# A change to a kernel

A Trainium2 kernel in raw Bass. Each change is traced through the code before it is run; then its result is given, and at the end why.

## The inputs

From the reference program:

~~~python
D_MODEL = 1024
BATCH = 1
SEQ = 128
DEPTH = 1
DEC_BATCH = 1
DEC_SEQ = 512
PAST_LEN = 128
GRID_W = 64
N_HEADS = 8
N_KV_HEADS = 2
GROUP = N_HEADS // N_KV_HEADS
HEAD_DIM = 64
ATTN_WIDTH = N_HEADS * HEAD_DIM
KV_WIDTH = N_KV_HEADS * HEAD_DIM
WINDOW = 128
BLOCK = 128
ROPE_THETA = 10000.0
AXIS_DIM = HEAD_DIM // 2
AXIS_FREQS = AXIS_DIM // 2
CONV_CH = D_MODEL - ATTN_WIDTH
CONV_K = 31
CONV_PAD = CONV_K // 2
IN_WIDTH = ATTN_WIDTH + 2 * KV_WIDTH + 2 * CONV_CH
MIX_WIDTH = ATTN_WIDTH + CONV_CH
N_KEYS = 128
N_EXPERTS = N_KEYS * N_KEYS
PEER_HEADS = 8
PEER_QDIM = 256
PEER_HALF = PEER_QDIM // 2
PEER_TOPK = 16
PEER_TOKEN_BLOCK = 128
EPS = 1e-6
kernel_name = "hybrid_dit_swa_conformer_peer_step"
_drawn_inputs = setup_inputs
def setup_inputs(seed: int = 0) -> dict:
    key = jax.random.key(seed)
    ks = jax.random.split(key, 24)
    f = jnp.float32
    n = lambda k, shape, s: jax.random.normal(k, shape, f) * s
    return {
        "x_prompt": n(ks[0], (BATCH, SEQ, D_MODEL), 1.0),
        "x_sample": n(ks[1], (DEC_BATCH, DEC_SEQ, D_MODEL), 1.0),
        "cache_k": n(ks[2], (DEC_BATCH, DEPTH, PAST_LEN, N_KV_HEADS, HEAD_DIM), 1.0),
        "cache_v": n(ks[3], (DEC_BATCH, DEPTH, PAST_LEN, N_KV_HEADS, HEAD_DIM), 1.0),
        "c": n(ks[4], (DEC_BATCH, D_MODEL), 1.0),
        "c_ctx": n(ks[5], (D_MODEL,), 1.0),
        "norm1": 1.0 + n(ks[6], (DEPTH, D_MODEL), 0.01),
        "norm2": 1.0 + n(ks[7], (DEPTH, D_MODEL), 0.01),
        "w_ada": n(ks[8], (DEPTH, D_MODEL, 6 * D_MODEL), 0.5 * D_MODEL ** -0.5),
        "b_ada": n(ks[9], (DEPTH, 6 * D_MODEL), 0.02),
        "w_in": n(ks[10], (DEPTH, D_MODEL, IN_WIDTH), D_MODEL ** -0.5),
        "w_out": n(ks[11], (DEPTH, MIX_WIDTH, D_MODEL), MIX_WIDTH ** -0.5),
        "q_norm": 1.0 + n(ks[12], (DEPTH, HEAD_DIM), 0.01),
        "k_norm": 1.0 + n(ks[13], (DEPTH, HEAD_DIM), 0.01),
        "attn_sink": n(ks[14], (DEPTH, N_HEADS), 0.5),
        "conv_dw": n(ks[15], (DEPTH, CONV_K, CONV_CH), CONV_K ** -0.5),
        "conv_dw_b": n(ks[16], (DEPTH, CONV_CH), 0.02),
        "conv_ln_g": 1.0 + n(ks[17], (DEPTH, CONV_CH), 0.01),
        "conv_ln_b": n(ks[18], (DEPTH, CONV_CH), 0.02),
        "conv_pw": n(ks[19], (DEPTH, CONV_CH, CONV_CH), CONV_CH ** -0.5),
        "peer_wq": n(ks[20], (DEPTH, D_MODEL, PEER_HEADS * PEER_QDIM), D_MODEL ** -0.5),
        "peer_keys": n(ks[21], (DEPTH, PEER_HEADS, 2, N_KEYS, PEER_HALF), PEER_HALF ** -0.5),
        "peer_u": n(ks[22], (DEPTH, N_EXPERTS, D_MODEL), D_MODEL ** -0.5),
        "peer_v": n(ks[23], (DEPTH, N_EXPERTS, D_MODEL), 1.0),
    }
def setup_inputs(seed=0):
    import zlib
    import numpy as np
    out = dict(_drawn_inputs(seed))
    spreads = {}
    factors = {'cache_k': 3.197,
     'cache_v': 11.356,
     'norm1': 5.718,
     'norm2': 11.131,
     'q_norm': 8.0,
     'k_norm': 5.518,
     'attn_sink': 8.0,
     'conv_dw_b': 4.348,
     'conv_ln_g': 36.58,
     'conv_ln_b': 17.754}
    for name, (base, spread) in spreads.items():
        noise = np.random.default_rng([zlib.crc32(name.encode()), seed]).standard_normal(out[name].shape)
        drawn = base * np.exp(spread * noise) if base else spread * noise
        out[name] = __import__('jax').numpy.asarray(drawn.astype(out[name].dtype))
    for name, factor in factors.items():
        out[name] = (out[name] * factor).astype(out[name].dtype)
    return out
~~~

## The kernel

This version passes the check below. Parts that the changes do not touch are left out, as marked.

~~~python
from contextlib import ExitStack
import concourse.bass as bass
from concourse import mybir
F32 = mybir.dt.float32
F32R = mybir.dt.float32r
BF16 = mybir.dt.bfloat16
U32 = mybir.dt.uint32
ACT = mybir.ActivationFunctionType
ALU = mybir.AluOpType
AX_X = mybir.AxisListType.X
P = 128
D = 1024
DC = D // P
T_L, T_P = 512, 128
N = T_L + T_P
TILES = N // P
TP = TILES - 1
ORDER = (4, 3, 2, 1, 0)
N_GATHER = 2
N_DENSE = TILES - N_GATHER
ND = N_DENSE * P
HEADS, KV, HD = 8, 2, 64
QC = HEADS * HD // P
QK = QC + 1
CC = 4
TAPS, PAD = 31, 15
NY = T_L + PAD + T_P
YP = T_L + PAD
PH = 8
SB = 2 * PH
TOP = 16
SLOTS = PH * TOP
KEYS = 128
EPS = 1e-6
SCALE = HD ** -0.5
MASKED = -1e30
RUNS = [(0, 1, 16), (1, 1, 8), (2, 1, 5), (3, 1, 4), (4, 1, 3), (5, 3, 2), (8, 8, 1)]
CAND = sum(n * w for _, n, w in RUNS)
RING = 4
N_ADA1, N_IN, N_ADA2, N_PW, N_OUT, N_WQ, N_ADA3 = 16, 14, 24, 4, 8, 16, 8
S_ADA1, S_IN, S_PW, S_OUT, S_WQ, S_ADA3, S_END = 0, 16, 54, 58, 66, 82, 90
ADA_G = 4
N_MID = N_ADA2 // ADA_G
ADA_H = ADA_G // 2
N_HALF = N_ADA2 // ADA_H
IN_KINDS = [("a", 0), ("g", 0), ("a", 1), ("g", 1), ("a", 2), ("g", 2), ("k", 0), ("q", 1), ("q", 2), ("q", 3), ("q", 4), ("a", 3), ("g", 3), ("v", 0)]
B_QK = IN_KINDS.index(("q", 4))
B_LAST = IN_KINDS.index(("g", 3))
def in_block(b):
    return S_IN + b + ADA_H * min(b, N_HALF)
def half_block(i):
    return in_block(i) + 1
V_NORM1, V_NORM2, V_BADA, V_COND, V_QG, V_KG, V_CW, V_CB, V_LG, V_LB, V_SINK = 0, 8, 16, 64, 80, 81, 82, 206, 210, 214, 218
V_END = V_SINK + HEADS
C_ID, C_SEL, C_ROT, C_MASK, C_IOTA, C_SUM, C_SPREAD, C_COS, C_SIN, C_END = 0, 128, 130, 258, 898, 1026, 1076, 1716, 2228, 2740
COLS = 32
M_SH1, M_SC1, M_G1, M_SH2, M_SC2, M_G2 = (8 * i for i in range(6))
GSTEPS = SLOTS // 16
NUMBER_STEPS = 2 + len(RUNS)
HEAD_STEPS = 2 * 5 * TILES + len(RUNS) + 5 * TILES + 2
GR = 4
GB = 16
JB = 8
STEPS = KEYS // JB
TG = 32
NG = ND // TG
QUAD = 4
# ... lines 68 to 80 left out
UNITS = attention_units()
N_UNITS = len(UNITS)
TAP_UNITS = 6
TAP_OPS = TAPS + 1
def build(nc, x_in, wblk, vecs, consts, kctx, vctx, keys, table, ublk, vtab, y_out, o_k, o_v):
    ctx = ExitStack()
    with ctx:
        def sb(name, shape, dt=F32):
            return ctx.enter_context(nc.sbuf_tensor(name, shape, dt))
        def sem(name):
            return ctx.enter_context(nc.semaphore(name))
# ... lines 92 to 95 left out
        mod = sb("mod", [P, 48, 2])
# ... lines 97 to 112 left out
        slab = sb("slab", [P, 38400])
        def view(c0, *shape):
            n = 1
            for k in shape:
                n *= k
            flat = slab[:, c0:c0 + n]
            names = "abcd"[:len(shape)]
            if len(shape) == 1:
                return flat
            return flat.rearrange(f"p ({' '.join(names)}) -> p {' '.join(names)}", **dict(zip(names, shape)))
        h = view(0, DC, N)
        ring = view(5120, RING, DC, P)
# ... lines 125 to 127 left out
        GLW = PAD + T_L + PAD + T_P + PAD
# ... lines 129 to 133 left out
        mix = view(28016, DC, N)
# ... lines 135 to 153 left out
        count = view(19248, CAND * TOP // 2).bitcast(BF16).rearrange("p (n k) -> p n k", n=CAND)
        accs = (view(9216, 2, D), view(23552, 2, D))
        e1u, e2u = (view(33792 + n, ND).bitcast(U32) for n in (0, ND))
        gnT, away = view(34560, ND), view(34944, 4, KEYS)
        hot_a, hot_b = view(15360, 4, 4, P), view(17408, 4, 4, P)
        gbuf = view(19456, 2, KEYS, TG)
        uraw, vraw = view(5120, 2, 2, DC, P), view(19456, 2, 2, D)
        rows = view(11264, GR, 2 * D)
        gin = view(33792, 2, NG, QUAD * TG)
        wgt = view(36864, 4, ND)
        slab_at = nc.lookup_mloc(slab).addr
        def split(name, c0, shape):
            return nc.alloc_sbuf_tensor_at(name, shape, F32R, offset=slab_at + 4 * c0)
        whi, uhi, vhi = split("whi", 0, [P, 2, ND]), split("uhi", 768, [P, 2, DC, P]), split("vhi", 3072, [P, 2, D])
        ulo, vlo, wlo = split("ulo", 5120, [P, 4, DC, P]), split("vlo", 19456, [P, 4, D]), split("wlo", 36864, [P, 4, ND])
        hhi, hlo = split("hhi", 27648, [P, DC, ND]), split("hlo", 30720, [P, DC, ND])
        g_dram = nc.dram_tensor("g_dram", [KEYS // QUAD, P, NG, QUAD * TG], F32).ap()
        psum = ctx.enter_context(nc.psum_tensor("psum", [P, 8, 512], F32))
        def bank(b, n=1):
            return psum[:, b:b + n, :].rearrange("p a n -> p (a n)")
        ld_vec = sem("ld_vec"); ld_x = sem("ld_x"); ld_con = sem("ld_con"); ld_sel = sem("ld_sel"); ld_key = sem("ld_key"); cond_zero = sem("cond_zero"); ones_set = sem("ones_set"); cond_set = sem("cond_set")
        mod_set = sem("mod_set"); row_copied = sem("row_copied"); ada_tp = sem("ada_tp"); blk_done = sem("blk_done")
        squares = sem("squares"); sums = sem("sums"); sums_read = sem("sums_read"); inverse = sem("inverse"); root = sem("root"); piled = sem("piled")
        scaled = sem("scaled"); h_ready = sem("h_ready"); lin_act = sem("lin_act"); lin_dve = sem("lin_dve"); spread = sem("spread")
        znorm = sem("znorm"); rd_set = sem("rd_set"); rot_done = sem("rot_done"); rot_read = sem("rot_read"); qk_ready = sem("qk_ready"); sc_done = sem("sc_done")
        sc_read = sem("sc_read"); mx_ready = sem("mx_ready"); ex_done = sem("ex_done"); p_ready = sem("p_ready"); tp_done = sem("tp_done")
        tp_read = sem("tp_read"); pv_done = sem("pv_done"); attn_ready = sem("attn_ready"); conv_step = sem("conv_step")
        centred = sem("centred"); yscaled = sem("yscaled"); y_ready = sem("y_ready"); sk_done = sem("sk_done"); sk_read = sem("sk_read")
        shifted = sem("shifted"); exped = sem("exped"); picked = sem("picked"); found = sem("found"); looked = sem("looked")
        ranked = sem("ranked"); folded = sem("folded"); number_step = sem("number_step"); valued = sem("valued"); h2_tp = sem("h2_tp")
        h2_tok = sem("h2_tok"); dve_step = sem("dve_step"); topk_step = sem("topk_step"); paced = sem("paced")
        paced_pool = sem("paced_pool"); by_slot = sem("by_slot"); slot_number = sem("slot_number"); slot_set = sem("slot_set"); tried = sem("tried"); dense_looked = sem("dense_looked"); halves_set = sem("halves_set")
        hot_a_set = sem("hot_a_set"); hot_b_set = sem("hot_b_set"); hot_c_set = sem("hot_c_set"); away_set = sem("away_set")
        g_made = sem("g_made"); g_first = sem("g_first"); g_laid = sem("g_laid"); hsplit = sem("hsplit"); uhi_set = sem("uhi_set"); ulo_set = sem("ulo_set")
        vhi_set = sem("vhi_set"); vlo_set = sem("vlo_set"); act_done = sem("act_done"); gel_set = sem("gel_set"); w_set = sem("w_set")
        whi_set = sem("whi_set"); wlo_set = sem("wlo_set"); out_done = sem("out_done"); row_used = sem("row_used")
        ix_copied = sem("ix_copied"); dots = sem("dots"); gelued = sem("gelued"); coef = sem("coef"); acc_set = sem("acc_set")
        summed = sem("summed"); evacuated = sem("evacuated"); fin_tp = sem("fin_tp"); fin_read = sem("fin_read"); stored = sem("stored")
        kv_stored = sem("kv_stored")
        lead_in = [sem(f"lead_in{i}") for i in range(N_ADA1)]
        ring_in = [sem(f"ring_in{i}") for i in range(RING)]
        u_in, v_in, g_in, g_out = ([sem(f"{n}{i}") for i in range(2)] for n in ("u_in", "v_in", "g_in", "g_out"))
        row_in = [sem(f"row_in{i}") for i in range(GR)]
        block = ctx.enter_context(nc.Block())
        def V(col, n=1):
            return vec[:, col:col + n]
        ident = con[:, C_ID:C_ID + P]
        lin, stat = (bank(0, 2), bank(2, 2)), bank(4, 2)
        def g_group(b):
            per = P // TG
            return ORDER[N_GATHER + b // per] * per + b % per
        def token_of(b):
            return g_group(b * 4 // TG) * TG + b * 4 % TG
        def hot_a_split(b):
            return 1 if b % 4 == 3 else 2
        def final_src(k):
            return accs[k][:, 0, :] if k < N_GATHER else rows[:, k - N_GATHER, 0:D]
        @block.sync
        def _(sp):
            def load(blk, n):
                def one(j, i=None):
                    at = blk + j
                    src = wblk[at] if i is None else wblk[bass.ds(i * RING + at, 1)].rearrange("a p c n -> (a p) c n")
                    sp.wait_ge(blk_done, at - RING + 1 if i is None else i * RING + (at - RING + 1))
                    sp.dma_start(ring[:, at % RING], src).then_inc(ring_in[at % RING], 16)
                whole = n // RING
                with sp.Fori(0, whole) as i:
                    for j in range(RING):
                        one(j, i)
                for j in range(whole * RING, n):
                    one(j)
# ... lines 225 to 230 left out
            for j in range(RING):
                sp.wait_ge(blk_done, j + 1)
                sp.dma_start(ring[:, j], wblk[S_IN + j]).then_inc(ring_in[j], 16)
            for dst, src in ((con[:, C_ROT:], consts[:, C_ROT:]), (kc, kctx), (vc, vctx)):
                sp.dma_start(dst, src).then_inc(ld_con, 16)
            load(S_IN + RING, S_OUT - S_IN - RING)
            sp.dma_start(keyT, keys).then_inc(ld_key, 16)
            load(S_OUT, S_END - S_OUT)
            vv = vtab.rearrange("(i j two) n -> j i (two n)", i=KEYS, two=2)
            def u_pair(b, r):
                sp.dma_start(uraw[:, b].rearrange("p two c n -> p (two c n)"), ublk[r].rearrange("a p n -> (a p) n")).then_inc(u_in[b], 16)
            def v_pair(b, r):
                sp.dma_start(vraw[:, b].rearrange("p two n -> p (two n)"), vv[r].rearrange("a i n -> (a i) n")).then_inc(v_in[b], 16)
            def weights_quad(b, r):
                sp.dma_start(gin[:, b].rearrange("p g m -> p (g m)"), g_dram[r].rearrange("a i g m -> (a i) (g m)")).then_inc(g_in[b], 16)
            def load_quad(q_, odd, last=False):
                sp.wait_ge(act_done, 4 * q_ - 2)
                u_pair(0, bass.ds(2 * q_, 1))
                sp.wait_ge(out_done, 4 * q_ - 2)
                v_pair(0, bass.ds(2 * q_, 1))
                sp.wait_ge(act_done, 4 * q_)
                u_pair(1, bass.ds(2 * q_ + 1, 1))
                if not last:
                    sp.wait_ge(w_set, 4 * q_)
                    weights_quad(1 - odd, bass.ds(q_ + 1, 1))
                sp.wait_ge(out_done, 4 * q_)
                v_pair(1, bass.ds(2 * q_ + 1, 1))
            def group_out(b, q0, q1, done):
                sp.dma_start(g_dram[q0:q1, :, g_group(b), :].rearrange("q i m -> i q m"),
                             gbuf[:, b % 2].rearrange("p k t -> p (k t)").rearrange("p (q m) -> p q m", m=QUAD * TG)[:, q0:q1, :]).then_inc(done, 16)
            quads = KEYS // QUAD
            sp.wait_ge(blk_done, S_END)
            for b in range(2):
                u_pair(b, slice(b, b + 1))
# ... lines 265 to 288 left out
        def _(pe):
            def weights(seq, i=None):
                if seq < N_ADA1:
                    pe.wait_ge(lead_in[seq], 16)
                    return lead[seq]
                n = 16 * ((seq - N_ADA1) // RING + 1)
                pe.wait_ge(ring_in[seq % RING], n if i is None else i * 16 + n)
                return ring[:, seq % RING]
            def ada(seq, b, j0=0, j1=ADA_G):
                for j in range(j0, j1):
                    w = weights(seq + j - j0)
                    for c in range(DC):
                        at = COLS * (c % 4)
                        last = pe.matmul(psum[at:at + COLS, b, j * P:(j + 1) * P], scond[:, c, :], w[:, c, :], start=(c < 4), stop=(c >= DC - 4))
                    last.then_inc(blk_done, 1)
            def ada_turn(rows_, b, g):
                for j in range(ADA_G):
                    col = 2 * (ADA_G * g + j)
                    last = pe.matmul(psum[:, b, col:col + 2], rows_[:, j * P:(j + 1) * P], con[:, C_SEL:C_SEL + 2], start=True, stop=True)
                return last
            def both(dst, w, src, l0, p0, start, stop):
                pe.matmul(dst[:, 0:512], w, src[:, l0:l0 + T_L], start=start, stop=stop)
                return pe.matmul(dst[:, 512:N], w, src[:, p0:p0 + T_P], start=start, stop=stop)
            def column_sum(src, chunks, k):
                if k:
                    pe.wait_ge(sums_read, k)
                for c in range(chunks):
                    last = both(stat, ones[:], src[:, c, :], 0, T_L, c == 0, c == chunks - 1)
                last.then_inc(sums, 1)
            def linear(dst, w, src, chunks=DC, p0=T_L, fresh=None):
                for c in range(chunks):
                    if fresh is not None:
                        pe.wait_ge(h_ready, fresh + c + 1)
                    last = both(dst, w[:, c, :], src[:, c, :], 0, p0, c == 0, c == chunks - 1)
                last.then_inc(blk_done, 1)
# ... lines 324 to 337 left out
            def spread_root(c):
                pe.wait_ge(sums_read, 2) if c < 1 else pe.wait_ge(znorm, c)
                both(stat, con[0:2 * QK, C_SPREAD + P * c:C_SPREAD + P * (c + 1)], rq[0:2 * QK, :], 0, T_L, True, True).then_inc(spread, 1)
            def rotate(c):
                pe.wait_ge(znorm, c + 1)
                if c:
                    pe.wait_ge(rot_read, c)
                pe.matmul(psum[:, 6, :], con[:, C_ROT:C_ROT + P], z[:, c, 0:T_L], start=True, stop=True).then_inc(rot_done, 1)
            def root_sums():
                pe.wait_ge(ld_con, 48)
                pe.wait_ge(lin_act, B_QK + 1)
                pe.wait_ge(sums_read, 1)
                for c in range(QK):
                    last = both(stat[0:2 * QK], con[:, C_SUM + 10 * c:C_SUM + 10 * c + 10], zsq[:, c, :], 0, T_L, c == 0, c == QK - 1)
                last.then_inc(sums, 1)
            for b, (kind, _) in enumerate(IN_KINDS):
                if b >= 2:
                    pe.wait_ge(lin_act, b - 1)
                w = weights(in_block(b))
                if kind == "v":
                    for t in range(TILES):
                        for c in range(DC):
                            last = pe.matmul(lin[b % 2][:, t * P:(t + 1) * P], h[:, c, t * P:(t + 1) * P], w[:, c, :],
                                             start=(c == 0), stop=(c == DC - 1))
                    last.then_inc(blk_done, 1)
                elif b == B_LAST:
                    pe.wait_ge(root, 2)
                    spread_root(0)
                    pe.wait_ge(mod_set, N_MID)
                    for c in range(DC):
                        last = both(lin[b % 2], w[:, c, :], h[:, c, :], 0, T_L, c == 0, c == DC - 1)
                        if c == DC - 1:
                            last.then_inc(blk_done, 1)
                        if c % 2:
                            spread_root(c // 2 + 1)
# ... lines 373 to 401 left out
            def turned(un):
                nk = UNITS[un][4]
                pe.wait_ge(rd_set, un + 1)
                for j in range(4):
                    k = 4 * un + j
                    if k >= 2:
                        pe.wait_ge(tp_read, k - 1)
                    for b in range(nk):
                        last = pe.matmul(psum[:, 2 * (k % 2), b * P:(b + 1) * P], sm[un % 3][:, j, b * P:(b + 1) * P], diag[:, un % 2, j, :],
                                         start=True, stop=True)
                    last.then_inc(tp_done, 1)
            def values(un):
                t, pair, spans, _, nk = UNITS[un]
                pe.wait_ge(tp_read, 4 * un + 4)
                if un >= 2:
                    pe.wait_ge(attn_ready, un - 1)
                kb = 0
                for at, own, t0, m in spans:
# ... lines 420 to 426 left out
                last.then_inc(pv_done, 1)
            def conv_sum(src):
                for c in range(CC):
                    pe.matmul(psum[:, 4, :], ones[:], src[:, c, 0:512], start=(c == 0), stop=(c == CC - 1))
                    last = pe.matmul(psum[:, 5, 0:NY - 512], ones[:], src[:, c, 512:NY], start=(c == 0), stop=(c == CC - 1))
                last.then_inc(sums, 1)
            pe.wait_ge(znorm, QK)
            pe.wait_ge(rot_read, QK)
            pe.wait_ge(mod_set, 1 + N_MID)
            pe.wait_ge(lin_act, N_IN)
            for un in range(2):
                if un == 1:
                    pe.wait_ge(qk_ready, QK)
                score(un)
            for un in range(N_UNITS):
                if un + 2 < N_UNITS:
                    score(un + 2)
                if un == N_UNITS - 2:
                    pe.wait_ge(conv_step, CC * TAP_OPS)
                    pe.wait_ge(sc_read, 4 * N_UNITS)
                    conv_sum(y)
                turned(un)
                if un == N_UNITS - 1:
                    pe.wait_ge(sums_read, 3)
                    pe.wait_ge(squares, 2)
                    conv_sum(view(0, CC, NY))
                if un:
                    values(un - 1)
            values(N_UNITS - 1)
            pe.wait_ge(y_ready, CC)
            pe.wait_ge(attn_ready, N_UNITS)
            for b in range(N_PW):
                if b >= 2:
                    pe.wait_ge(lin_act, N_IN + b - 1)
                linear(lin[b % 2], weights(S_PW + b), y, CC, YP)
            pe.wait_ge(lin_act, N_IN + N_PW)
            def out_blocks(i, first):
                for j in range(RING):
                    pe.wait_ge(lin_dve, max(j - 1, 0) + 1 if first else i * RING + j)
                    linear(lin[j % 2], weights(S_OUT + j, None if first else i), mix)
            pe.wait_ge(mod_set, 1 + N_MID)
            out_blocks(0, True)
            with pe.Fori(1, N_OUT // RING) as i:
                out_blocks(i, False)
            pe.wait_ge(piled, DC - 2)
            both(stat, ones[:], h[:, 0, :], 0, T_L, True, False)
            pe.wait_ge(squares, 2 + DC)
            both(stat, ones[:], h[:, DC - 1, :], 0, T_L, False, True).then_inc(sums, 1)
            pe.wait_ge(lin_dve, N_OUT + 1)
            def key_scores(b, i=None):
                at = b % RING
                pe.wait_ge(lin_act, N_IN + N_PW + b + 1 if i is None else i * RING + (N_IN + N_PW + b + 1))
                if i is None:
                    if b >= 2:
                        pe.wait_ge(sk_read, b - 1)
                else:
                    pe.wait_ge(sk_read, i * RING + (b - 1))
                kt = keyT[:, b, :] if i is None else keyT[:, bass.ds(i * RING + b, 1), :].rearrange("p a n -> p (a n)")
                for k, t in enumerate(ORDER):
                    b0 = 4 + 2 * (b % 2) + k // 4
                    last = pe.matmul(psum[:, b0, (k % 4) * P:(k % 4 + 1) * P], q[:, at, t * P:(t + 1) * P], kt, start=True, stop=True)
                last.then_inc(sk_done, 1)
            def query_blocks(i, first):
                for j in range(RING):
                    pe.wait_ge(lin_act, N_IN + N_PW + max(j - 1, 0) if first else i * RING + (N_IN + N_PW + j - 1))
                    linear(lin[j % 2], weights(S_WQ + j, None if first else i), h, fresh=DC if first and j == 0 else None)
                    if first and j < 2:
                        key_scores(j)
                    elif not first or j > 2:
                        key_scores(j - 1, None if first else i)
# ... lines 497 to 501 left out
            for k in range(N_GATHER):
                t = ORDER[k]
                for half in range(2):
                    for c in range(4):
                        last = pe.transpose(psum[:, 2 * k + half, c * P:(c + 1) * P], h[:, 4 * half + c, t * P:(t + 1) * P], ident)
                    last.then_inc(h2_tp, 1)
            pe.wait_ge(sk_read, SB)
            for g in range(N_ADA3 // ADA_G):
# ... lines 510 to 541 left out
            def activations(n, jj):
                b = jj % 2
                pe.wait_ge(uhi_set, n + 1)
                pe.wait_ge(ulo_set, n + 1)
                pe.wait_ge(gel_set, n - 1)
                m_ = 0
                for c in range(DC):
                    for w, m in ((uhi[:, b], hhi), (uhi[:, b], hlo), (ulo[:, jj % 4], hhi)):
                        last = pe.matmul(psum[:, b, 0:ND], w[:, c, :], m[:, c, :], start=(m_ == 0), stop=(m_ == 3 * DC - 1))
                        m_ += 1
                last.then_inc(act_done, 1)
            def outputs(n, jj, start, stop):
                b, r = jj % 2, jj % 4
                for s_ in (whi_set, wlo_set, vhi_set, vlo_set):
                    pe.wait_ge(s_, n + 1)
                for t in range(N_DENSE):
                    part = slice(t * P, (t + 1) * P)
                    for half in range(2):
                        cols = slice(512 * half, 512 * (half + 1))
                        for k, (w, m) in enumerate(((whi[:, b], vhi[:, b]), (whi[:, b], vlo[:, r]), (wlo[:, r], vhi[:, b]))):
                            last = pe.matmul(psum[:, 2 + 2 * t + half, :], w[:, part], m[:, cols], start=start and k == 0, stop=stop and k == 2)
                last.then_inc(out_done, 1)
# ... lines 564 to 586 left out
        def _(act):
            def add_shift(half, col):
                for c in range(DC):
                    act.wait_ge(scaled, DC * half + c + 1)
                    act.activation(h[:, c, 0:T_L], h[:, c, 0:T_L], ACT.Identity, bias=mod[:, col + c, 0:1])
                    act.activation(h[:, c, T_L:N], h[:, c, T_L:N], ACT.Identity, bias=mod[:, col + c, 1:2]).then_inc(h_ready, 1)
            act.wait_ge(ld_vec, 16)
            act.wait_ge(cond_zero, 1)
            act.activation(scond[:, :, 0:2], V(V_COND, 2 * DC).rearrange("p (c k) -> p c k", k=2), ACT.Silu).then_inc(cond_set, 1)
            act.wait_ge(ld_x, 16)
            act.activation(h, x[:], ACT.Square).then_inc(squares, 1)
            def copy_rows(done, dst, b):
                act.wait_ge(blk_done, done)
                act.copy(dst, psum[:, b, :]).then_inc(row_copied, 1)
            groups1 = N_ADA1 // ADA_G
            for g in range(groups1):
# ... lines 603 to 607 left out
            for b, (kind, c) in enumerate(IN_KINDS):
                act.wait_ge(blk_done, in_block(b) + 1)
                src = lin[b % 2][:, 0:N]
                if kind == "v":
                    act.copy(vtok.rearrange("p t n -> p (t n)"), src).then_inc(lin_act, 1)
                elif kind in "kq":
                    act.copy(z[:, c, :], src)
                    act.activation(zsq[:, c, :], src, ACT.Square).then_inc(lin_act, 1)
                else:
                    left, right, func = (ga, gap, ACT.Copy) if kind == "a" else (gg, ggp, ACT.Sigmoid)
                    act.activation(left[:, c, :], src[:, 0:T_L], func)
                    act.activation(right[:, c, :], src[:, T_L:N], func).then_inc(lin_act, 1)
                g = b // 2
                if b % 2 and b < N_HALF:
# ... lines 622 to 631 left out
            def exps(un):
                b, nk = un % 3, UNITS[un][4]
                act.wait_ge(mx_ready, un + 1)
                for j in range(4):
                    act.activation(sm[b][:, j, 0:nk * P], sm[b][:, j, 0:nk * P], ACT.Exp, bias=nm[:, b, j:j + 1], accum_out=rs[:, b, j:j + 1])
                act.activation(es[:, b, :], sd[:, b, :], ACT.Exp).then_inc(ex_done, 1)
            def lay(un):
                nk = UNITS[un][4]
                if un >= 2:
                    act.wait_ge(pv_done, un - 1)
                for j in range(4):
                    k, at = 4 * un + j, 2 * (j % 2) + j // 2
                    act.wait_ge(tp_done, k + 1)
                    act.copy(pt[:, un % 2, 0:nk, at, :], psum[:, 2 * (k % 2), 0:nk * P].rearrange("p (k n) -> p k n", k=nk)).then_inc(tp_read, 1)
            def mixed(un):
                t, pair, _, _, _ = UNITS[un]
                act.wait_ge(pv_done, un + 1)
                act.copy(mix[:, 2 * pair:2 * pair + 2, t * P:(t + 1) * P],
                         psum[:, 1 + 2 * (un % 2), 0:2 * P].rearrange("p (h n) -> p h n", h=2)).then_inc(attn_ready, 1)
            exps(0)
            for un in range(N_UNITS):
                if un + 1 < N_UNITS:
                    exps(un + 1)
                else:
                    act.wait_ge(centred, CC)
                    act.activation(view(0, CC, NY), y, ACT.Square).then_inc(squares, 1)
                lay(un)
                if un:
                    mixed(un - 1)
            act.wait_ge(inverse, 3)
            act.activation(rb, rb, ACT.Sqrt).then_inc(root, 1)
            mixed(N_UNITS - 1)
            for c in range(CC):
                act.wait_ge(yscaled, c + 1)
                act.activation(y[:, c, :], y[:, c, :], ACT.Silu, bias=V(V_LB + c), scale=V(V_LG + c)).then_inc(y_ready, 1)
            act.dma_start(o_k, z[:, 0, T_L:N]).then_inc(kv_stored, 16)
            act.dma_start(o_v, vtok[:, TP, :]).then_inc(kv_stored, 16)
            for b in range(N_PW):
                act.wait_ge(blk_done, S_PW + b + 1)
                act.copy(mix[:, QC + b, :], lin[b % 2][:, 0:N]).then_inc(lin_act, 1)
            with act.Fori(0, N_OUT) as i:
                act.wait_ge(lin_dve, i + 2)
                act.activation(h[:, bass.ds(i, 1), :], x[:, bass.ds(i, 1), :], ACT.Square).then_inc(squares, 1)
            act.wait_ge(inverse, 4)
            act.activation(rb[:, 0:N], rb[:, 0:N], ACT.Sqrt).then_inc(root, 1)
            add_shift(1, M_SH2)
            act.wait_ge(kv_stored, 32)
            act.wait_ge(h_ready, 2 * DC)
            act.copy(hhi[:], h[:, :, 0:ND]).then_inc(hsplit, 1)
            def queries(i, first):
                for j in range(RING):
                    act.wait_ge(blk_done, S_WQ + j + 1 if first else i * RING + (S_WQ + j + 1))
                    if not first:
                        act.wait_ge(sk_done, i * RING + (j + 1 - RING))
                    act.copy(q[:, j, :], lin[j % 2][:, 0:N]).then_inc(lin_act, 1)
            queries(0, True)
            with act.Fori(1, N_WQ // RING) as i:
                queries(i, False)
            for k in range(N_GATHER):
                for half in range(2):
                    act.wait_ge(h2_tp, 2 * k + half + 1)
                    act.copy(h2tok[:, k, 512 * half:512 * (half + 1)], psum[:, 2 * k + half, :]).then_inc(h2_tok, 1)
            for g in range(N_ADA3 // ADA_G):
                copy_rows(S_ADA3 + ADA_G * (g + 1), modrow[2][:, g], 4 + g)
            def u_lead(n, jj, first=False):
                act.wait_ge(u_in[jj // 2 % 2], n * 4 - 4 * (jj % 4) + 16)
                if not (first and jj < 2):
                    act.wait_ge(act_done, n - 1)
                act.copy(uhi[:, jj % 2], uraw[:, jj // 2 % 2, jj % 2]).then_inc(uhi_set, 1)
            act.wait_ge(shifted, 1)
            act.activation(ex, ex, ACT.Exp).then_inc(exped, 1)
# ... lines 703 to 705 left out
            for k in range(N_DENSE):
                t = ORDER[N_GATHER + k]
                act.wait_ge(by_slot, k + 1)
                act.copy(eT[:, t * P:(t + 1) * P], psum[:, k, 0:P]).then_inc(slot_number, 1)
                act.copy(gT[:, t * P:(t + 1) * P], psum[:, k, P:2 * P])
                act.activation(gnT[:, t * P:(t + 1) * P], psum[:, k, P:2 * P], ACT.Copy, scale=-1.0).then_inc(slot_set, 1)
            def distance(b):
                if b % (P // 4) == 0:
                    act.wait_ge(halves_set, b * 4 // P + 1)
                col = token_of(b) + 3
                act.activation(away[:, b % 4, :], con[:, C_IOTA:C_IOTA + KEYS], ACT.Abs, bias=e2T[:, col:col + 1], scale=-1.0).then_inc(away_set, 1)
            def hot_row(b):
                col = token_of(b) + 3
                act.wait_ge(away_set, b + 1)
                if b >= 4:
                    act.wait_ge(g_made, b - 3)
                act.activation(hot_b[:, b % 4, 3, :], away[:, b % 4, :], ACT.Relu, bias=gT[:, col:col + 1], scale=gnT[:, col:col + 1])\
                    .then_inc(hot_c_set, 1)
# ... lines 724 to 739 left out
            gwf = gw[:].rearrange("p t s -> p (t s)")
            def v_lead(n, jj, first=False):
                act.wait_ge(v_in[jj // 2 % 2], n * 4 - 4 * (jj % 4) + 16)
                if not (first and jj < 2):
                    act.wait_ge(out_done, n - 1)
                act.copy(vhi[:, jj % 2, :], vraw[:, jj // 2 % 2, jj % 2, :]).then_inc(vhi_set, 1)
            def gelu(n, jj):
                act.wait_ge(act_done, n + 1)
                act.activation(wgt[:, jj % 4, :], psum[:, jj % 2, 0:ND], ACT.Gelu).then_inc(gel_set, 1)
            def w_lead(n, jj):
                act.wait_ge(w_set, n + 1)
                act.copy(whi[:, jj % 2, :], wgt[:, jj % 4, :]).then_inc(whi_set, 1)
            def coefficients(n, jj, static=False):
                for e in range(2):
                    at = 2 * (jj % JB) + e
                    act.wait_ge(dots, 2 * n + (e + 1))
                    act.activation(ge[:, at:at + 1], av[:, at:at + 1], ACT.Gelu).then_inc(gelued, 1)
                    act.wait_ge(gelued, 2 * n + (e + 1))
                    g_col = slice(2 * n + e, 2 * n + e + 1) if static else bass.ds(2 * n + e, 1)
                    act.activation(cf[:, at:at + 1], gwf[:, g_col], ACT.Copy, scale=ge[:, at:at + 1]).then_inc(coef, 1)
            for jj in range(JB):
                if jj < 2:
# ... lines 762 to 790 left out
        def _(v):
            steps = [0]
            def step(ins):
                steps[0] += 1
                return ins.then_inc(dve_step, 1)
            def settle():
                v.wait_ge(dve_step, steps[0])
            def read_mod(k, b, n, col):
                v.wait_ge(ada_tp, k)
                bias = V(V_BADA + col, n).unsqueeze(2).broadcast_to([P, n, 2])
                v.tensor_tensor(mod[:, col:col + n, :], psum[:, b, 0:2 * n].rearrange("p (c k) -> p c k", k=2), bias, ALU.add).then_inc(mod_set, 1)
                v.wait_ge(mod_set, k)
            def norm_gain(half, scale_col, norm_col):
                for k in range(2):
                    step(v.scalar_tensor_tensor(out=gain[:, half, k, :], in0=mod[:, scale_col:scale_col + DC, k], scalar=1.0,
                                                in1=V(norm_col, DC), op0=ALU.add, op1=ALU.mult))
                settle()
            def inverse_mean(k, r, src, width):
                v.wait_ge(sums, k)
                v.tensor_scalar(r, src, 1.0 / width, EPS, ALU.mult, ALU.add).then_inc(sums_read, 1)
                v.wait_ge(sums_read, k)
                v.reciprocal(r, r).then_inc(inverse, 1)
            def rms_scale(half, root_k):
                v.wait_ge(root, root_k)
                for c in range(DC):
                    v.scalar_tensor_tensor(out=h[:, c, 0:T_L], in0=x[:, c, 0:T_L], scalar=gain[:, half, 0, c:c + 1], in1=rb[:, 0:T_L],
                                           op0=ALU.mult, op1=ALU.mult)
                    v.scalar_tensor_tensor(out=h[:, c, T_L:N], in0=x[:, c, T_L:N], scalar=gain[:, half, 1, c:c + 1], in1=rb[:, T_L:N],
                                           op0=ALU.mult, op1=ALU.mult).then_inc(scaled, 1)
# ... lines 820 to 835 left out
            def gate(c, ready):
                v.wait_ge(lin_act, ready)
                step(v.tensor_tensor(gl[:, c, PAD:PAD + T_L], ga[:, c], gg[:, c], ALU.mult))
                step(v.tensor_tensor(gl[:, c, 2 * PAD + T_L:GLW - PAD], gap[:, c], ggp[:, c], ALU.mult))
                settle()
# ... lines 841 to 853 left out
            def unit_root(c):
                v.wait_ge(spread, c + 1)
                v.scalar_tensor_tensor(out=z[:, c, :], in0=z[:, c, :], scalar=V(V_QG if c else V_KG), in1=stat[:, 0:N],
                                       op0=ALU.mult, op1=ALU.mult).then_inc(znorm, 1)
            def place_turn(c):
                v.wait_ge(znorm, c + 1)
                if c >= 2:
                    v.wait_ge(qk_ready, c - 1)
                step(v.tensor_tensor(rope[:, c % 2, 0, :], z[:, c, 0:T_L], con[:, C_COS:C_COS + T_L], ALU.mult))
                v.wait_ge(rot_done, c + 1)
                v.tensor_tensor(rope[:, c % 2, 1, :], psum[:, 6, :], con[:, C_SIN:C_SIN + T_L], ALU.mult).then_inc(rot_read, 1)
                settle()
                v.wait_ge(rot_read, c + 1)
                v.tensor_tensor(z[:, c, 0:T_L], rope[:, c % 2, 0, :], rope[:, c % 2, 1, :], ALU.add).then_inc(qk_ready, 1)
# ... lines 868 to 874 left out
            def mask_and_max(un):
# ... lines 876 to 881 left out
                for j in range(4):
                    v.wait_ge(sc_done, 2 * un + j // 2 + 1)
                    v.tensor_tensor_reduce(out=sm[b][:, j, 0:w], in0=psum[:, 4 + j, 0:w], in1=con[:, C_MASK + m0 * P:C_MASK + m0 * P + w], scale=SCALE,
                                           scalar=sink[:, j:j + 1], op0=ALU.add, op1=ALU.max, accum_out=mx[:, b, j:j + 1]).then_inc(sc_read, 1)
                v.wait_ge(sc_read, 4 * un + 4)
                step(v.tensor_scalar(nm[:, b, :], mx[:, b, :], -1.0, None, ALU.mult))
                v.tensor_tensor(sd[:, b, :], sink, mx[:, b, :], ALU.subtract).then_inc(mx_ready, 1)
            def reciprocals(un):
                b = un % 3
                v.wait_ge(ex_done, un + 1)
                step(v.tensor_tensor(rd[:, b, :], rs[:, b, :], es[:, b, :], ALU.add))
                settle()
                step(v.reciprocal(rd[:, b, :], rd[:, b, :]))
                settle()
                if un >= 2:
                    v.wait_ge(tp_done, 4 * (un - 1))
                v.tensor_tensor(diag[:, un % 2], ident.unsqueeze(1).broadcast_to([P, 4, P]), rd[:, b, :].unsqueeze(2).broadcast_to([P, 4, P]), ALU.mult)\
                    .then_inc(rd_set, 1)
# ... lines 900 to 905 left out
            for un in range(N_UNITS):
# ... lines 907 to 910 left out
                if un == N_UNITS - 2:
                    v.wait_ge(sums, 3)
                    v.tensor_scalar(rb, stat[:, 0:NY], 1.0 / (CC * P), None, ALU.mult).then_inc(sums_read, 1)
                    v.wait_ge(sums_read, 3)
                    v.wait_ge(conv_step, CC * TAP_OPS)
                    for c in range(CC):
                        v.tensor_tensor(y[:, c, :], y[:, c, :], rb, ALU.subtract).then_inc(centred, 1)
                if un + 1 < N_UNITS:
                    reciprocals(un + 1)
            inverse_mean(4, rb, stat[:, 0:NY], CC * P)
            v.wait_ge(root, 3)
            v.wait_ge(centred, CC)
            for c in range(CC):
                v.tensor_tensor(y[:, c, :], y[:, c, :], rb, ALU.mult).then_inc(yscaled, 1)
            v.wait_ge(mod_set, 1 + N_MID)
            norm_gain(1, M_SC2, V_NORM2)
            for j in range(N_OUT):
                v.wait_ge(blk_done, S_OUT + j + 1)
                for k, (c0, c1) in enumerate(((0, T_L), (T_L, N))):
                    last = v.scalar_tensor_tensor(out=x[:, j, c0:c1], in0=lin[j % 2][:, c0:c1], scalar=mod[:, M_G1 + j, k:k + 1], in1=x[:, j, c0:c1],
                                                  op0=ALU.mult, op1=ALU.add)
                last.then_inc(lin_dve, 1)
                if j >= 2:
                    v.wait_ge(squares, 2 + j)
                    if j >= 3:
                        v.wait_ge(piled, j - 2)
                    v.tensor_tensor(h[:, 0, :], h[:, 0, :], h[:, j - 1, :], ALU.add).then_inc(piled, 1)
            v.wait_ge(lin_dve, N_OUT + 1)
            inverse_mean(5, rb[:, 0:N], stat[:, 0:N], D)
            rms_scale(1, 4)
            v.wait_ge(scaled, 2 * DC)
            v.wait_ge(hsplit, 1)
            v.tensor_tensor(hlo[:], h[:, :, 0:ND], hhi[:].bitcast(F32), ALU.subtract).then_inc(hsplit, 1)
            def hold():
                v.sem_inc(paced, 1)
            def numbers(i):
                v.wait_ge(folded, i * TILES)
                v.tensor_reduce(ef[:, :, bass.ds((i - 1) * TOP, TOP)], half, AX_X, ALU.add).then_inc(looked, 1)
            def search(i, first):
                k = [0]
                def tk(ins):
                    k[0] += 1
                    return ins.then_inc(topk_step, 1)
                def own():
                    v.wait_ge(topk_step, i * HEAD_STEPS + (1 + k[0]))
                    hold()
                for s_ in range(2):
                    def sc(t):
                        return psum[:, 4 + 2 * s_ + t // 4, (t % 4) * P:(t % 4 + 1) * P]
                    v.wait_ge(sk_done, i * 2 + (s_ + 1))
                    if s_ == 0 and not first:
                        v.wait_ge(number_step, i * NUMBER_STEPS)
                    hold()
                    for t in range(TILES):
# ... lines 965 to 1001 left out
                if not first:
                    numbers(i)
                    v.wait_ge(valued, i * TILES)
                    v.wait_ge(looked, i)
                tk(v.tensor_copy(topf[:], topi[:]))
# ... lines 1007 to 1016 left out
            def tried_numbers(k):
                t = N_GATHER + k
                v.tensor_tensor(hit[:, t], place[:, t], eid[:, t, :].unsqueeze(2).broadcast_to([P, CAND, TOP]), ALU.mult).then_inc(tried, 1)
            def dense_numbers(k):
                t = N_GATHER + k
                v.wait_ge(tried, k + 1)
                v.tensor_reduce(ef[:, t, (PH - 1) * TOP:PH * TOP], hit[:, t].rearrange("p n k -> p k n"), AX_X, ALU.add).then_inc(dense_looked, 1)
            def u_rest(n, jj):
                v.wait_ge(uhi_set, n + 1)
                v.tensor_tensor(ulo[:, jj % 4], uraw[:, jj // 2 % 2, jj % 2], uhi[:, jj % 2].bitcast(F32), ALU.subtract).then_inc(ulo_set, 1)
            exh = ex.rearrange("p t h k -> p (t h) k")
            v.wait_ge(found, PH)
            v.wait_ge(number_step, PH * NUMBER_STEPS)
            v.wait_ge(looked, PH - 1)
            tried_numbers(0)
# ... lines 1032 to 1078 left out
            def w_rest(n, jj):
                v.wait_ge(whi_set, n + 1)
                v.wait_ge(w_set, n + 1)
                v.tensor_tensor(wlo[:, jj % 4, :], wgt[:, jj % 4, :], whi[:, jj % 2, :].bitcast(F32), ALU.subtract).then_inc(wlo_set, 1)
            def v_rest(n, jj):
                v.wait_ge(vhi_set, n + 1)
                v.tensor_tensor(vlo[:, jj % 4, :], vraw[:, jj // 2 % 2, jj % 2, :], vhi[:, jj % 2, :].bitcast(F32), ALU.subtract).then_inc(vlo_set, 1)
            def weigh(n, jj):
                v.wait_ge(gel_set, n + 1)
                v.wait_ge(g_in[jj // QUAD], 2 * n - 2 * jj + 16)
                m = jj % QUAD
                wb = wgt[:, jj % 4, :].rearrange("p (g t) -> p g t", t=TG)
                v.tensor_tensor(wb, wb, gin[:, jj // QUAD, :, m * TG:(m + 1) * TG], ALU.mult).then_inc(w_set, 1)
            def dot(n, jj, k, e):
                sl = 2 * jj + e
                v.wait_ge(row_in[sl % GR], 8 * n - 8 * (jj % (GR // 2)) + 16)
                v.scalar_tensor_tensor(out=rows[:, sl % GR, 0:D], in0=rows[:, sl % GR, 0:D], scalar=1.0, in1=h2tok[:, k, :],
                                       op0=ALU.mult, op1=ALU.mult, accum_out=av[:, sl:sl + 1]).then_inc(dots, 1)
            def add_row(n, jj, k, e, first=False):
                sl = 2 * jj + e
                v.wait_ge(coef, 2 * n + (e + 1))
                if not first:
                    v.wait_ge(row_used, 2 * n + e)
                v.scalar_tensor_tensor(out=accs[k][:, e, :], in0=rows[:, sl % GR, D:2 * D], scalar=cf[:, sl:sl + 1], in1=accs[k][:, e, :],
                                       op0=ALU.mult, op1=ALU.add).then_inc(row_used, 1)
            def expert_step(i, k, first=False, last=False):
                for jj in range(JB):
                    n = i * JB + jj
                    v_rest(n, jj)
                    if not (last and jj == JB - 1 or first and jj == 0):
                        u_rest(n + 1, (jj + 1) % JB)
                    weigh(n, jj)
                    dot(n, jj, k, 0)
                    w_rest(n, jj)
                    dot(n, jj, k, 1)
                    for e in range(2):
                        add_row(n, jj, k, e, first and jj == 0 and e == 0)
# ... lines 1116 to 1235 left out
def kernel(x_prompt, x_sample, cache_k, cache_v, c, c_ctx, norm1, norm2, w_ada, b_ada, w_in, w_out, q_norm, k_norm, attn_sink,
# ... lines 1237 to 1240 left out
    def by_feature(x):
        x = np.asarray(x)
        return np.ascontiguousarray(x.reshape(x.shape[0], -1, P).transpose(2, 1, 0))
    def blocks(w):
        w = np.asarray(w)
        w = w.reshape(w.shape[0] // P, P, w.shape[1] // P, P).transpose(2, 1, 0, 3)
        return np.pad(w, ((0, 0), (0, 0), (0, DC - w.shape[2]), (0, 0)))
# ... lines 1248 to 1264 left out
    def put(col, x):
        x = np.asarray(x)
        vecs[:, col:col + x.shape[1]] = x
# ... lines 1268 to 1271 left out
    put(V_QG, np.tile(np.asarray(q_norm[0]), 2)[:, None])
    put(V_KG, np.tile(np.asarray(k_norm[0]), 2)[:, None])
# ... lines 1274 to 1293 left out
    args = [nc.dram_tensor(n, x.shape, F32, kind="ExternalInput").ap() for n, x in ins.items()]
    args += [nc.dram_tensor(n, x, F32, kind="ExternalOutput").ap() for n, x in outs.items()]
    build(nc, *args)
    got = run_bass_kernel_spmd(nc, [ins], core_ids=[0]).results[0]
    def by_token(y):
        return np.ascontiguousarray(y.transpose(2, 1, 0).reshape(1, y.shape[2], D))
# ... lines 1300 to 1303 left out
~~~

## The check

Each version is built for the chip and then run in the instruction-level simulator with its race detector on. The run must end, and the outputs must be finite and agree with the reference within bounds. A version can fail by a data race, a semaphore race, a deadlock, NaN or inf, wrong values, a read of memory that it has not written, or a refusal by the build. The simulator fills memory that was never written with NaN and refuses most reads of bytes that still belong to an earlier tile. The race detector takes semaphore waits and drains, with what follows from them, as order. Queue order serves between TensorE's matmuls and transposes, except in the row-tile case below; on another engine it does not order a compute instruction's write after an earlier compute instruction's read, whatever the distance. It also counts as data races, when nothing orders them, two engines on one PSUM bank and 32-partition quadrant, reads included; two matmuls from different row tiles of one tiling mode into one bank and quadrant; and two Pool instructions in which different Q7 cores both read or both write the same 16 partitions, the cores being counted from each operand's start partition. A wait on an engine's compute instruction covers its earlier compute instructions. Most reads of SBUF or PSUM bytes last written under another tensor's name are refused, padding included.

## Change 1, to the kernel above

~~~diff
--- before.py
+++ after.py
@@ -166,6 +166,8 @@
             return nc.alloc_sbuf_tensor_at(name, shape, F32R, offset=slab_at + 4 * c0)
         whi, uhi, vhi = split("whi", 0, [P, 2, ND]), split("uhi", 768, [P, 2, DC, P]), split("vhi", 3072, [P, 2, D])
         ulo, vlo, wlo = split("ulo", 5120, [P, 4, DC, P]), split("vlo", 19456, [P, 4, D]), split("wlo", 36864, [P, 4, ND])
+        mhi, mlo = split("mhi", 19824, [P, DC, N]), split("mlo", 11904, [P, DC, N])
+        ohi, olo = split("ohi", 24944, [P, 2, DC, P]), split("olo", 36352, [P, 2, DC, P])
         hhi, hlo = split("hhi", 27648, [P, DC, ND]), split("hlo", 30720, [P, DC, ND])
         g_dram = nc.dram_tensor("g_dram", [KEYS // QUAD, P, NG, QUAD * TG], F32).ap()
         psum = ctx.enter_context(nc.psum_tensor("psum", [P, 8, 512], F32))
@@ -180,7 +182,7 @@
         tp_read = sem("tp_read"); pv_done = sem("pv_done"); attn_ready = sem("attn_ready"); conv_step = sem("conv_step")
         centred = sem("centred"); yscaled = sem("yscaled"); y_ready = sem("y_ready"); sk_done = sem("sk_done"); sk_read = sem("sk_read")
         shifted = sem("shifted"); exped = sem("exped"); picked = sem("picked"); found = sem("found"); looked = sem("looked")
-        ranked = sem("ranked"); folded = sem("folded"); number_step = sem("number_step"); valued = sem("valued"); h2_tp = sem("h2_tp")
+        ranked = sem("ranked"); folded = sem("folded"); number_step = sem("number_step"); valued = sem("valued"); h2_tp = sem("h2_tp"); mix_hi = sem("mix_hi"); mix_lo = sem("mix_lo"); out_hi = sem("out_hi"); out_lo = sem("out_lo")
         h2_tok = sem("h2_tok"); dve_step = sem("dve_step"); topk_step = sem("topk_step"); paced = sem("paced")
         paced_pool = sem("paced_pool"); by_slot = sem("by_slot"); slot_number = sem("slot_number"); slot_set = sem("slot_set"); tried = sem("tried"); dense_looked = sem("dense_looked"); halves_set = sem("halves_set")
         hot_a_set = sem("hot_a_set"); hot_b_set = sem("hot_b_set"); hot_c_set = sem("hot_c_set"); away_set = sem("away_set")
@@ -457,17 +459,22 @@
             pe.wait_ge(attn_ready, N_UNITS)
             for b in range(N_PW):
                 if b >= 2:
-                    pe.wait_ge(lin_act, N_IN + b - 1)
+                    pe.wait_ge(mix_lo, QC + b - 1)
                 linear(lin[b % 2], weights(S_PW + b), y, CC, YP)
-            pe.wait_ge(lin_act, N_IN + N_PW)
-            def out_blocks(i, first):
-                for j in range(RING):
-                    pe.wait_ge(lin_dve, max(j - 1, 0) + 1 if first else i * RING + j)
-                    linear(lin[j % 2], weights(S_OUT + j, None if first else i), mix)
+            pe.wait_ge(mix_lo, DC)
+            half_cols = N // 2
+            def out_block(j):
+                pe.wait_ge(out_lo, j + 1)
+                pe.wait_ge(lin_dve, max(j - 1, 0) + 1)
+                for c in range(DC):
+                    for k, (w, m) in enumerate(((ohi[:, j % 2], mhi), (ohi[:, j % 2], mlo), (olo[:, j % 2], mhi))):
+                        for part in range(2):
+                            last = pe.matmul(lin[j % 2][:, 512 * part:512 * part + half_cols], w[:, c, :], m[:, c, half_cols * part:half_cols * (part + 1)],
+                                             start=(c == 0 and k == 0), stop=(c == DC - 1 and k == 2))
+                last.then_inc(blk_done, 1)
             pe.wait_ge(mod_set, 1 + N_MID)
-            out_blocks(0, True)
-            with pe.Fori(1, N_OUT // RING) as i:
-                out_blocks(i, False)
+            for j in range(N_OUT):
+                out_block(j)
             pe.wait_ge(piled, DC - 2)
             both(stat, ones[:], h[:, 0, :], 0, T_L, True, False)
             pe.wait_ge(squares, 2 + DC)
@@ -666,12 +673,25 @@
                 act.activation(y[:, c, :], y[:, c, :], ACT.Silu, bias=V(V_LB + c), scale=V(V_LG + c)).then_inc(y_ready, 1)
             act.dma_start(o_k, z[:, 0, T_L:N]).then_inc(kv_stored, 16)
             act.dma_start(o_v, vtok[:, TP, :]).then_inc(kv_stored, 16)
+            for c in range(QC):
+                act.copy(mhi[:, c], mix[:, c]).then_inc(mix_hi, 1)
+            def out_lead(j):
+                seq = S_OUT + j
+                act.wait_ge(ring_in[seq % RING], 16 * ((seq - N_ADA1) // RING + 1))
+                if j >= 2:
+                    act.wait_ge(blk_done, seq - 1)
+                act.copy(ohi[:, j % 2], ring[:, seq % RING]).then_inc(out_hi, 1)
             for b in range(N_PW):
                 act.wait_ge(blk_done, S_PW + b + 1)
-                act.copy(mix[:, QC + b, :], lin[b % 2][:, 0:N]).then_inc(lin_act, 1)
-            with act.Fori(0, N_OUT) as i:
-                act.wait_ge(lin_dve, i + 2)
-                act.activation(h[:, bass.ds(i, 1), :], x[:, bass.ds(i, 1), :], ACT.Square).then_inc(squares, 1)
+                act.copy(mhi[:, QC + b], lin[b % 2][:, 0:N]).then_inc(mix_hi, 1)
+                act.sem_inc(lin_act, 1)
+                if 1 <= b <= 2:
+                    out_lead(b - 1)
+            for j in range(N_OUT):
+                if j + 2 < N_OUT:
+                    out_lead(j + 2)
+                act.wait_ge(lin_dve, j + 2)
+                act.activation(h[:, j, :], x[:, j, :], ACT.Square).then_inc(squares, 1)
             act.wait_ge(inverse, 4)
             act.activation(rb[:, 0:N], rb[:, 0:N], ACT.Sqrt).then_inc(root, 1)
             add_shift(1, M_SH2)
@@ -924,12 +944,23 @@
                 v.tensor_tensor(y[:, c, :], y[:, c, :], rb, ALU.mult).then_inc(yscaled, 1)
             v.wait_ge(mod_set, 1 + N_MID)
             norm_gain(1, M_SC2, V_NORM2)
+            def out_rest(j):
+                v.wait_ge(out_hi, j + 1)
+                v.tensor_tensor(olo[:, j % 2], ring[:, (S_OUT + j) % RING], ohi[:, j % 2].bitcast(F32), ALU.subtract).then_inc(out_lo, 1)
+            for c in range(DC):
+                v.wait_ge(mix_hi, c + 1)
+                src = mix[:, c] if c < QC else lin[c % 2][:, 0:N]
+                v.tensor_tensor(mlo[:, c], src, mhi[:, c].bitcast(F32), ALU.subtract).then_inc(mix_lo, 1)
+                if QC + 1 <= c <= QC + 2:
+                    out_rest(c - QC - 1)
             for j in range(N_OUT):
                 v.wait_ge(blk_done, S_OUT + j + 1)
-                for k, (c0, c1) in enumerate(((0, T_L), (T_L, N))):
-                    last = v.scalar_tensor_tensor(out=x[:, j, c0:c1], in0=lin[j % 2][:, c0:c1], scalar=mod[:, M_G1 + j, k:k + 1], in1=x[:, j, c0:c1],
+                for c0, c1, at, k in ((0, N // 2, 0, 0), (N // 2, T_L, 512, 0), (T_L, N, 512 + T_L - N // 2, 1)):
+                    last = v.scalar_tensor_tensor(out=x[:, j, c0:c1], in0=lin[j % 2][:, at:at + c1 - c0], scalar=mod[:, M_G1 + j, k:k + 1], in1=x[:, j, c0:c1],
                                                   op0=ALU.mult, op1=ALU.add)
                 last.then_inc(lin_dve, 1)
+                if j + 2 < N_OUT:
+                    out_rest(j + 2)
                 if j >= 2:
                     v.wait_ge(squares, 2 + j)
                     if j >= 3:
~~~

### Trace

1. Hunks in order.
 - Names: `mhi` covers slab words 19824..24944, `mlo` 11904..17024, `ohi` 24944..26992, `olo` 36352..38400.
 - Semaphores `mix_hi`, `mix_lo`, `out_hi`, `out_lo` are new.
 - PE: the PW guard becomes `mix_lo`. The out projection becomes `out_block`, three F32R products in two 320-column parts, unrolled over 8 blocks.
 - ACT: four `mhi` copies follow the two output DMAs. PW copies go to `mhi` with `act.sem_inc(lin_act, 1)`. `out_lead` copies weights, and the squares loop is unrolled.
 - DVE: `out_rest`, eight `mlo` subtractions, and evacuation in three pieces.

2. Bytes. `mhi`, `mlo` and `ohi` each end where their shapes say: 8·640 = 5120 words and 2·8·128 = 2048 words. `olo` ends at 38400, exactly the slab's end. None meets `h` (0..5120), `ring` (5120..9216) or `mix` (28016..33136), and they do not meet each other. No SBUF growth follows, since all sit at `slab_at`. The homes of `y`, `z`, `vtok`, `rb` and the attention scratch are in lines left out, so overlap with those cannot be judged here.

3. Operand legality. The output is `lin[j % 2][:, 512 * part:512 * part + half_cols]`, so columns 0..320 fall in one bank and 512..832 in the next. Each matmul stays within one bank, with 320 moving columns. `start` is true only at c=0, k=0, once per part, and each part owns its bank, so one part's clear does not disturb the other's sum. `stop` is at c=7, k=2. ACT writes the F32R leads and DVE writes the rests, the same forms as `hhi` and `hlo`. DVE's subtraction from `lin` has one PSUM input, and the other operand is `mhi` in SBUF. Legal.

4. Evacuation indices. Pieces are x 0..320 from 0..320, x 320..512 from 512..704, and x 512..640 from `512 + T_L - N // 2` = 704..832. Gates are k = 0, 0, 1. All 640 tokens are covered with the right modulation.

5. PW banks by hand. Block 0 writes banks 0,1. ACT waits `blk_done` 55, copies, and `mix_hi` becomes 5. DVE c=4 waits 5, reads `lin[0]`, and `mix_lo` becomes 5. PE b=2 waits `QC + b - 1` = 5, so both readers have finished with banks 0,1. Block 3 waits 6, covering c=5 and banks 2,3. Before `out_block(0)`, `pe.wait_ge(mix_lo, DC)` covers c=7. ACT and DVE never read one bank together, because the DVE read waits for the ACT copy.

6. Can the PW phase deadlock? ACT at b=1 does its copy first (`mix_hi` 6), then `out_lead(0)`: seq 58, slot 2, `ring_in[2]` at 16·(42//4+1) = 176. That load needs `blk_done` 55, which holds after PW block 0. DVE at c=5 increments `mix_lo` to 6 before `out_rest(0)`, so PE b=3 is not held by it. ACT at b=2 runs `out_lead(1)`, seq 59, whose load needs `blk_done` 56. No cycle.

7. Out loop. At j=2, `out_lead(2)` waits `seq - 1` = 59, meaning out block 0 is complete and `ohi[:, 0]` is free. DVE issues `out_rest(2)` after its own wait for 59, so `olo[:, 0]` is free too. PE j=2 waits `out_lo` 3 and `lin_dve` 2; j=0 needs `lin_dve` 1, an initial increment ACT's `j + 2` also counts. At j=5 the last `out_lead(7)` needs `blk_done` 64, met by out block 5. `squares` still reaches 2+8, and `piled` is unchanged.

8. Ring reuse. The reload of seq 62 waits `blk_done` 59. Out block 0 waited `out_lo` 1, which follows DVE's ring read and, through `out_hi`, ACT's. Both readers are covered although PE no longer reads the ring in these blocks. WQ weights still wait on their own `ring_in` counts.

9. Is `act.sem_inc(lin_act, 1)` a hazard? The Trainium skill's PSUM page says a sequencer increment is no completion signal. Does anyone rely on one here? The reuse of banks and data now goes by `mix_lo`. The next waits are `N_IN + N_PW` = 18 for WQ, which PE reaches after the whole out projection. The sequencer has issued the four increments before it can issue query copies, and the first query copy waits a block behind that PE wait. Different increments cannot meet it.

10. The four new ACT reads: `act.copy(mhi[:, c], mix[:, c]).then_inc(mix_hi, 1)`, c = 0..3. Who wrote `mix[:, 0:4]`? ACT did, in `mixed`, with `attn_ready`. The last one is `mixed(N_UNITS - 1)`, issued after the `rb` square root, and it writes two chunks `2 * pair:2 * pair + 2`. With QC=4 these are among the chunks read, whichever pair the last unit has. Formerly only PE read them, behind `pe.wait_ge(attn_ready, N_UNITS)`.

11. Does some ACT wait between cover that write? The waits after `mixed(N_UNITS - 1)` are `act.wait_ge(yscaled, c + 1)`. DVE's first `yscaled` follows `sums` 4, `root` 3 and `centred`. `root` 3 comes from the square root, issued before the last `mixed`, so it covers only earlier instructions. `sums` 4 comes from PE's second convolution sum, placed before `values(N_UNITS - 1)`. None depends on `attn_ready` N_UNITS. The DMA starts do not wait either. ACT's first wait through PE's `attn_ready` is `blk_done` in the PW loop, after the four copies.

12. Is queue order enough? Four SiLU instructions sit between. The VectorE page of the Trainium skill warns that a same-engine read after write needs a semaphore, shows a ScalarE accumulator read stale, and says one intervening DVE op removes the effect on silicon. It does not promise that for ACT, and the check takes only waits and drains as order outside TensorE. The surrounding code waits for such reads, as in `act.wait_ge(h_ready, 2 * DC)` before `hhi` and `v.wait_ge(w_set, n + 1)` in `w_rest` with a `dot` between. No line closes this access. Whether distance excuses it is the remaining doubt.

13. Weighing. Values, counts, banks and ring reuse all hold. The unseen slab layout leaves an overlap risk that cannot be settled. The one visible fault is the unordered ACT read of `mix` after ACT's last write. It lies on every schedule and would be met before the out projection, so the forecast is a data race, tempered by the four instructions in between.

Verdict before the run: it fails with a data race (chance of passing: 45 in 100).

### Result

The version failed with a data race.

~~~text
RaceCondition: Single-core race (core 0)
READ(slab) without proper synchronization with prior op WRITE(slab) which is Activation instruction #183, but this READ is only synchronized with Activation instructions through #182.
Prior Instruction I-4221 : ACT TensorCopy wait:S[pv_done]>=10 out=[dt.float32@slab_set+29680:[[38400, 128], [640, 2], [1, 128]]] in=[dt.float32@psum_set+1536:[[4096, 128], [1, 256]]]  update:S[attn_ready]++1
Current Instruction I-4234 : ACT TensorCopy out=[dt.float32r@mhi_55_set+1280:[[5120, 128], [1, 640]]] in=[dt.float32@slab_set+29296:[[38400, 128], [1, 640]]]  update:S[mix_hi]++1
~~~

## Trying a fix

Steps 10 and 11 found it: the write at 29680, behind `pv_done` 10, is the last `mixed`; the read at 29296 is `mix[:, 2]` in the `mhi` copies. Step 12's four SiLUs give no order. ACT must wait for `attn_ready` at `N_UNITS` before copying.

~~~diff
--- before.py
+++ after.py
@@ -674,4 +674,5 @@
             act.dma_start(o_k, z[:, 0, T_L:N]).then_inc(kv_stored, 16)
             act.dma_start(o_v, vtok[:, TP, :]).then_inc(kv_stored, 16)
+            act.wait_ge(attn_ready, N_UNITS)
             for c in range(QC):
                 act.copy(mhi[:, c], mix[:, c]).then_inc(mix_hi, 1)
~~~

`attn_ready` reaches `N_UNITS` only through the last `mixed`, so its write is complete before the first `mhi` copy, and `mix_hi` passes that order to DVE. The producer is issued earlier on ACT and needs only `values(N_UNITS - 1)`, so no cycle arises. The chief risk is an overlap of `mhi`, `mlo`, `ohi` or `olo` with slab tensors in left-out lines, such as `z` during its store, which the first race may hide. Chance of passing: 76 in 100.

The patched version passed the check.

The pass confirms the cause: a wait on the last `mixed` orders it before the copies. The patch cures the fault without undoing any of the change, though the version was not run on a chip. The wait also holds the copies of chunks 0 and 1, which the last unit does not write, so it could stand before c = 2.

## Why change 1 failed

The rule comes from the check and its message: ACT's queue order does not order this read after the write. Before the change PE was the reader, behind `pe.wait_ge(attn_ready, N_UNITS)`. The VectorE page of the Trainium skill reports stale same-engine reads, but says one intervening DVE op removed them. Here the engine is ScalarE, and four SiLUs and two copies stand before the read that the message names. Neither run was on a chip, so whether stale data would be read there is not settled.

The trace in hindsight. Steps 10 and 11 decided it: no ACT wait before the four copies reaches the last `mixed`.

The result settles the doubt in step 12: the distance does not excuse the read under this check. Four SiLUs stand before the first copy, and the copy the message names has two further copies before it. The layout doubt in step 2 rested on left-out lines. The patched version keeps those addresses and passes, so the check finds no harmful overlap there. It also keeps `act.sem_inc(lin_act, 1)`, which step 9 closed.

To carry over. When a buffer's read moves from one engine to the engine that wrote it, check that the old consumer's semaphore wait moves with it, or that another wait or a drain covers the last write. Trace each existing wait back to see whether it covers the last write or only the instruction before it.
